# A change to a kernel

A Trainium2 kernel in Tile for eight cores. Each change is traced through the code before it is run; then its result is given, and at the end why.

## The inputs

From the reference program:

~~~python
D_MODEL = 2048
BATCH = 1
SEQ = 256
DEPTH = 1
MIX_WIDTH = D_MODEL
POOL_WIDTH = MIX_WIDTH // 2
RWKV_WIDTH = MIX_WIDTH - POOL_WIDTH
POOL_WINDOWS = (2, 4, 8, 16)
N_POOL_GROUPS = len(POOL_WINDOWS)
POOL_GROUP = POOL_WIDTH // N_POOL_GROUPS
HEAD_SIZE = 64
N_RWKV_HEADS = RWKV_WIDTH // HEAD_SIZE
D_DECAY_LORA = 64
D_AAA_LORA = 64
D_MV_LORA = 32
D_GATE_LORA = 160
D_FF = 4 * D_MODEL
D_PLE = 256
NORM_EPS = 1e-6
GN_EPS = 64e-5
SHIFT_WIDTH = 3 * RWKV_WIDTH + D_DECAY_LORA + D_AAA_LORA + D_GATE_LORA
IN_WIDTH = POOL_WIDTH + SHIFT_WIDTH
kernel_name = "hymba_pool_rwkv7_hybrid"
_drawn_inputs = setup_float32
def setup_float32(seed: int = 0) -> dict:
    key = jax.random.key(0)
    ks = iter(jax.random.split(key, 40))
    f32 = jnp.float32
    def nrm(shape, scale):
        return jax.random.normal(next(ks), shape, f32) * scale
    def unif(shape, lo, hi):
        return jax.random.uniform(next(ks), shape, f32, minval=lo, maxval=hi)
    L, Lm1, D, R = DEPTH, DEPTH - 1, D_MODEL, RWKV_WIDTH
    return {
        "x": nrm((BATCH, SEQ, D), 1.0),
        "p": nrm((DEPTH, BATCH, SEQ, D_PLE), 1.0),
        "attn_norm": 1.0 + nrm((L, D), 0.02),
        "w_in": nrm((L, D, IN_WIDTH), D ** -0.5),
        "mu_shift": unif((L, SHIFT_WIDTH), 0.0, 1.0),
        "w_vres_dn": nrm((Lm1, D, D_MV_LORA), D ** -0.5),
        "mu_vres": unif((Lm1, D_MV_LORA), 0.0, 1.0),
        "v0": nrm((Lm1, R), 0.5),
        "v_up": nrm((Lm1, D_MV_LORA, R), D_MV_LORA ** -0.5),
        "pool_w": nrm((L, N_POOL_GROUPS, POOL_GROUP, POOL_GROUP), POOL_GROUP ** -0.5),
        "pool_scale": 0.5 + nrm((L, POOL_WIDTH), 0.1),
        "w0": unif((L, R), -4.0, 1.0),
        "w_up": nrm((L, D_DECAY_LORA, R), D_DECAY_LORA ** -0.5),
        "a0": nrm((L, R), 0.3),
        "a_up": nrm((L, D_AAA_LORA, R), D_AAA_LORA ** -0.5),
        "g_up": nrm((L, D_GATE_LORA, R), D_GATE_LORA ** -0.5),
        "k_k": 0.85 + nrm((L, R), 0.05),
        "k_a": 1.0 + nrm((L, R), 0.05),
        "r_k": nrm((L, N_RWKV_HEADS, HEAD_SIZE), 0.1),
        "gn_g": 1.0 + nrm((L, R), 0.02),
        "gn_b": nrm((L, R), 0.02),
        "w_out": nrm((L, MIX_WIDTH, D), MIX_WIDTH ** -0.5),
        "mlp_norm": 1.0 + nrm((L, D), 0.02),
        "w_ffn_up": nrm((L, D, D_FF), D ** -0.5),
        "w_ffn_down": nrm((L, D_FF, D), D_FF ** -0.5),
        "ple_norm": 1.0 + nrm((L, D), 0.02),
        "w_ple_gate": nrm((L, D, D), D ** -0.5),
        "w_ple_proj": nrm((L, D_PLE, D), D_PLE ** -0.5),
        "final_norm": 1.0 + nrm((D,), 0.02),
    }
def setup_float32(seed=0):
    import zlib
    import numpy as np
    out = dict(_drawn_inputs(seed))
    spreads = {}
    factors = {'attn_norm': 3.654,
     'k_k': 47.686,
     'k_a': 2.773,
     'gn_g': 155.484,
     'gn_b': 165.842,
     'mlp_norm': 10.407,
     'ple_norm': 200.0,
     'final_norm': 20.332,
     'p': 8.0,
     'pool_scale': 6.216,
     'w_ple_gate': 8.0,
     'w_ple_proj': 8.0}
    for name, (base, spread) in spreads.items():
        noise = np.random.default_rng([zlib.crc32(name.encode()), seed]).standard_normal(out[name].shape)
        drawn = base * np.exp(spread * noise) if base else spread * noise
        out[name] = __import__('jax').numpy.asarray(drawn.astype(out[name].dtype))
    for name, factor in factors.items():
        out[name] = (out[name] * factor).astype(out[name].dtype)
    return out
def setup_inputs():
    return {k: jnp.asarray(v).astype(jnp.bfloat16) for k, v in setup_float32(0).items()}
~~~

## The kernel

This version passes the check below. Parts that the changes do not touch are left out, as marked.

~~~python
import math
import ml_dtypes
import numpy as np
import concourse.bass as bass
from concourse import mybir
ALL = ("core_a", "core_b", "hbm")
AF = mybir.ActivationFunctionType
OP = mybir.AluOpType
BF = mybir.dt.bfloat16
F32 = mybir.dt.float32
def input_shard_spec():
    spec = {
        "w_out": (None, None, ALL),
        "w_ffn_up": (None, None, ALL),
        "w_ffn_down": (None, ALL, None),
        "w_ple_gate": (None, None, ALL),
        "w_ple_proj": (None, None, ALL),
        "pool_w": (None, ("core_a", "core_b"), None, "hbm"),
        "r_k": (None, ALL, None),
        "final_norm": (ALL,),
    }
    for n in ("pool_scale", "w0", "a0", "k_k", "k_a", "gn_g", "gn_b", "mlp_norm", "ple_norm"):
# ... lines 23 to 42 left out
_MN = ["us", "ui", "u16", "l16", "u32", "l32", "l64", "i64"]
def _const_pack():
    ms = _masks()
    ident = np.eye(128, dtype=np.float32)
    bo = np.kron(np.eye(2), np.ones((64, 64))).astype(np.float32)
    p = np.arange(128)
    blk4 = (p[:, None] // 4 == p[None, :] // 4).astype(np.float32)
    tm = (p[:, None] == 4 * np.arange(32)[None, :]).astype(np.float32)
    hsel = np.kron(np.eye(2), np.ones((64, 1))).astype(np.float32)
    parts = [ident, blk4, tm, hsel, bo, np.ones((128, 128), np.float32)] + [ms[n] for n in _MN]
    return np.concatenate(parts, 1).astype(ml_dtypes.bfloat16)
def _pool_mats():
    out = np.zeros((4, 256, 256), np.float32)
    for gi, win in enumerate((2, 4, 8, 16)):
        for t in range(256):
            lo = max(0, t - win + 1)
            out[gi, lo:t + 1, t] += 1.0 / min(t + 1, win)
            out[gi, t, t] -= 1.0
    return out.astype(ml_dtypes.bfloat16)
def _lora_coefs():
    co = np.zeros((288, 4), np.float32)
    co[0:64] = (0, 0, 1, 1)
    co[64:128] = (1, 0, 0, 1)
    co[128:] = (0, 0, 0.5, 0.5)
    return co.reshape(8, 36, 4)
def kernel(tc, ins, outs):
    nc = tc.nc
    G8 = [list(range(8))]
    NCH, C = 4, 64
    with tc.sbuf_pool(name="sb", bufs=1) as sb, tc.psum_pool(name="pp", bufs=1) as pp:
        cnt = [0]
        def T(shape, dt=BF, name=None, tag=None):
            cnt[0] += 1
            if name is None and tuple(shape)[1:] == (256,) and dt == F32:
                return sb.tile(shape, dt, name=f"t{cnt[0]}", tag="tf", bufs=7)
            if name is None and tuple(shape) == (128, 4, 64) and dt == BF:
                return sb.tile(shape, dt, name=f"t{cnt[0]}", tag="m4", bufs=16)
            if name is None and tuple(shape) == (128, 4, 128) and dt == F32:
                return sb.tile(shape, dt, name=f"t{cnt[0]}", tag="rl", bufs=2)
            if tag is not None:
                return sb.tile(shape, dt, name=name, tag=tag, bufs=1)
            return sb.tile(shape, dt, name=name or f"t{cnt[0]}")
        def PS(dt=F32):
            cnt[0] += 1
            t = pp.tile([128, 512], F32, name=f"ps{cnt[0]}", tag="ps", bufs=7)
            return t[:] if dt == F32 else t[:].bitcast(BF)
        V, A, PE = nc.vector, nc.scalar, nc.tensor
# ... lines 90 to 104 left out
        with tc.collective(replica_groups=G8, shared_outs=[s[:] for s in shared], sems=26) as cc, tc.manual_schedule():
            semi = [0]
            def send(dst, src, pat="R p f -> S p R f", kind="repeat"):
                i = semi[0]
                semi[0] += 1
                inc = cc.remote_dma_broadcast_einops(dst, src, remote_sem=cc.sems[i], **{kind: pat})
                cc.wait_inc(cc.sems[i], inc, acquire=[dst])
            x = ins["x"]
            w_in = ins["w_in"]
            SY = nc.sync
            GP = nc.gpsimd
# ... lines 116 to 119 left out
            NC_ = _const_pack().shape[1]
# ... lines 121 to 123 left out
            warm = sb.tile([128, 512], BF, name="warm", tag="rl", bufs=2)
# ... lines 125 to 131 left out
            def addrow(eng, sv, name, ap, n=1, w=128):
                o = nrow.get(id(sv), 0)
                rows[name] = (sv, o)
                eng.dma_start(out=sv[o:o + n, 0:w], in_=ap)
                nrow[id(sv)] = o + n
            xown = T([128, 512], name="xown")
            def xload(eng, q):
                eng.dma_start(out=xs[:, q], in_=xv[:, :, q * 512:(q + 1) * 512])
# ... lines 140 to 156 left out
            def lwd(src, o, i, lo, hi):
                SY.dma_start(out=lw[o:o + hi - lo, i, :], in_=src[lo:hi, :])
            ws = {}
            def wsec(nm, base, hf):
                if nm not in ws:
                    ws[nm] = {"k": x2w[:, 0], "r": x2w[:, 1]}.get(nm) if nm != "v" else T([128, 16, 128], name="wv", tag="wv")
                src = w_in[0, hf * 1024:(hf + 1) * 1024, bass.ds(psy * 128 + base, 128)]
                SY.dma_start(out=ws[nm][:, hf * 8:(hf + 1) * 8, :], in_=src.rearrange("(k p) c -> p k c", p=128))
            wp = T([128, 16, 256], name="wp", tag="wp")
            def wpd(q):
                src = w_in[0, q * 512:(q + 1) * 512, bass.ds((psy // 2) * 256, 256)]
                SY.dma_start(out=wp[:, q * 4:(q + 1) * 4, :], in_=src.rearrange("(k p) c -> p k c", p=128))
            wo = T([128, 16, 256], name="wo", tag="wo2")
            def wod(q):
                SY.dma_start(out=wo[:, q * 4:q * 4 + 4, :], in_=ins["w_out"][0, q * 512:(q + 1) * 512, :].rearrange("(k p) c -> p k c", p=128))
# ... lines 172 to 186 left out
            def wvd(q):
                src = w_in[0, q * 512:(q + 1) * 512, bass.ds(psy * 128 + 3072, 128)]
                SY.dma_start(out=gate_v[:, q * 4:(q + 1) * 4, :], in_=src.rearrange("(k p) c -> p k c", p=128))
# ... lines 190 to 197 left out
            def mb(n, k=2):
                return mk[n].unsqueeze(1).to_broadcast([128, k, 64])
            wps = pp.tile([128, 512], F32, name="wps", tag="wps", bufs=1)
            zer = T([128, 128], name="zer")
            V.memset(zer[:], 0.0)
            def keepwarm(n, w=4):
                for _ in range(n):
                    PE.matmul(wps[:, 0:w * 128], lhsT=zer[:], rhs=zer[:].unsqueeze(1).to_broadcast([128, w, 128]), start=True, stop=True)
# ... lines 206 to 219 left out
            def rsq(out, ssq, scale, eps, n, k=1):
                m = T([n, k], F32)
                V.tensor_scalar(m[:], ssq, scale, eps, OP.mult, OP.add)
                GP.tensor_tensor(out, m[:], nhalf[0:n, 0:k], OP.pow)
# ... lines 224 to 228 left out
            def zl_mm(q):
                for kt in range(4 * q, 4 * q + 4):
                    PE.matmul(zl_p[0:36, 0:256], lhsT=wl[:, kt, :], rhs=xT[:, kt, :], start=kt == 0, stop=kt == 15)
            rown = T([128, 1], F32, name="rown")
            an = T([128, 16], F32, name="an")
            blkf = sb.tile([128, 128], F32, name="blkf", tag="rl", bufs=2)
            identf = T([128, 128], F32, name="identf")
            tps = {}
            def xtr(q):
                tps[q] = [PS(BF).rearrange("p (k t) -> p k t", k=4) for _ in range(2)]
                for k in range(4):
                    for a in range(2):
                        PE.transpose(tps[q][k // 2][:, k % 2, a * 128:(a + 1) * 128], xs[:, q, a, k * 128:(k + 1) * 128], ident)
            def xev(q):
                for k in range(4):
                    kt = q * 4 + k
                    if k < 2:
                        V.tensor_scalar(xT[:, kt, :], tps[q][0][:, k, :], an[:, kt:kt + 1], None, OP.mult)
                    else:
                        A.activation(xT[:, kt, :], tps[q][1][:, k % 2, :], AF.Copy, scale=an[:, kt:kt + 1])
# ... lines 249 to 268 left out
            def unpack(sv, name, act=False):
                sv_p = PS(BF)
                PE.transpose(sv_p[:, 0:32], sv[:], ident[0:32, 0:32])
                sc = T([128, 32], F32, name=name)
                if act:
                    A.activation(sc[:], sv_p[:, 0:32], AF.Copy)
                else:
                    V.tensor_copy(sc[:], sv_p[:, 0:32])
                scs[id(sv)] = sc
            def col(n, j=0, p=128):
                sv, o = rows[n]
                return scs[id(sv)][0:p, o + j:o + j + 1]
# ... lines 281 to 291 left out
            def zmm(wt, n, zp, kts=range(16)):
                for kt in kts:
                    PE.matmul(zp[0:n, 0:256], lhsT=wt[:, kt, :], rhs=xT[:, kt, :], start=kt == 0, stop=kt == 15)
            def shift(nm, zp, n, mucol, outs_, deng, rbv=None):
                zc = zcs[nm]
                if zp is not None:
                    V.tensor_tensor(zc[:, 1:257], zp[0:n, 0:256], rb[0:n, :] if rbv is None else rbv, OP.mult)
                df = T([n, 256], F32)
                deng.tensor_tensor(df[:], zc[:, 0:256], zc[:, 1:257], OP.subtract)
                for o in outs_:
                    V.scalar_tensor_tensor(o, df[:], mucol, zc[:, 1:257], OP.mult, OP.add)
# ... lines 303 to 348 left out
            wpos = [0]
            def wuload(n):
                for i in range(wpos[0], min(wpos[0] + n, 16)):
                    cb, q = i // 4, i % 4
                    if i == wpos[0]:
                        V.memset(wu[0:1, q * 4, cb * 256:cb * 256 + 1], 0.0)
                    SY.dma_start(out=wu[:, q * 4:q * 4 + 4, cb * 256:cb * 256 + 256],
                                 in_=ins["w_ffn_up"][0, q * 512:(q + 1) * 512, cb * 256:cb * 256 + 256].rearrange("(k p) c -> p k c", p=128))
                wpos[0] += n
            unpack(svB, "scB", True)
            hw0, ha0, hka, omka = (T([128, 1], F32) for _ in range(4))
            GP.tensor_scalar(hw0[:], col("w0"), 0.5, None, OP.mult)
            GP.tensor_scalar(ha0[:], col("a0"), 0.5, None, OP.mult)
            GP.tensor_scalar(hka[:], col("ka"), 0.5, None, OP.mult)
            GP.tensor_scalar(omka[:], col("ka"), -0.5, 1.0, OP.mult, OP.add)
            k_ = T([128, 256], F32, name="k_")
            shift("k", None, 128, col("muk"), [k_[:]], V)
            kks = T([128, 256], name="kks", tag="kks")
            A.activation(kks[:], k_[:], AF.Square, scale=col("kk"))
            kk0 = T([128, 256], F32)
            V.tensor_scalar(kk0[:], k_[:], col("kk"), None, OP.mult)
            r_p = PS()
            zmm(ws["r"], 128, r_p)
            zr = zcs["r"]
            def lora(pairs, p, o):
                for n, (i, r) in enumerate(pairs):
                    PE.matmul(p[:, o:o + 256], lhsT=lw[:, i, :], rhs=lall[:, r, :], start=n == 0, stop=n == len(pairs) - 1)
# ... lines 376 to 383 left out
            rnt = T([128, 4], F32, name="rnt")
            GP.tensor_tensor(rnt[:], knm[:], nhalf[:], OP.pow)
            H2 = [slice(0, 128), slice(128, 256)]
            HS = (slice(0, 64), slice(64, 128))
            e5 = -0.5 * math.exp(-0.5)
            def F128(dt=F32):
                cnt[0] += 1
                return sb.tile([128, 128], dt, name=f"f{cnt[0]}", tag="f128", bufs=8)
            def M2(n=2, name=None, dt=BF):
                cnt[0] += 1
                if name:
                    return sb.tile([128, n, 64], dt, name=name)
                return sb.tile([128, n, 64], dt, name=f"m{cnt[0]}", tag=f"m2_{n}", bufs=18 if n == 2 else 8)
            def c2(ap):
                return ap.rearrange("p (c s) -> p c s", c=2)
            def PS3(n):
                return PS()[:, 0:64 * n].rearrange("p (c s) -> p c s", c=n)
            def mm4(out, lhsT, rhs, extra=()):
                for c in range(2):
                    for h in HS:
                        prs = [(lhsT, rhs), *extra]
                        for n, (l, r) in enumerate(prs):
                            PE.matmul(out(c)[h], lhsT=l(c)[h], rhs=r(c)[h], start=n == 0, stop=n == len(prs) - 1)
            def ch(t):
                return lambda c: t[:, c, :]
            fillers = []
            vz = []
            def vmm(kt):
                if kt == 0:
                    vz.append(PS())
                PE.matmul(vz[0][:, 0:256], lhsT=gate_v[:, kt, :], rhs=xT[:, kt, :], start=kt == 0, stop=kt == 15)
            for kt in range(16):
                fillers.append(lambda kt=kt: vmm(kt))
            zdt = T([128, 2, 2, 256], name="zdt", tag="pj")
            zpt, dT = zdt[:, 0], zdt[:, 1]
            rstd = T([128, 2], F32, name="rstd")
            qz = [None, None]
            def qmm(a, kt):
                if kt == 0:
                    qz[a] = PS()
                PE.matmul(qz[a][:, 0:256], lhsT=xT[:, kt, a * 128:(a + 1) * 128], rhs=wp[:, kt, :], start=kt == 0, stop=kt == 15)
                if kt == 15:
                    A.activation(zpt[:, a, :], qz[a][:, 0:256], AF.Copy, scale=rstd[:, a:a + 1])
            for a in range(2):
                for q in range(4):
                    for kt in range(4 * q, 4 * q + 4):
                        fillers.append(lambda a=a, kt=kt: qmm(a, kt))
            nfill = [0]
            def fill(n):
                for _ in range(n):
                    if nfill[0] < len(fillers):
                        fillers[nfill[0]]()
                        nfill[0] += 1
            wk = T([128, 8, 256], F32, name="wk", tag="xs")
            L, Ep, En, Ea, ta, km, r_, v_ = (wk[:, i, :] for i in range(8))
            at, rt, bt, kt_ = ([M2(2, f"{n}{h}") for h in range(2)] for n in ("at", "rt", "bt", "kt"))
            rtf, ktf, MrkT = ([M2(2, f"{n}{h}", F32) for h in range(2)] for n in ("rtf", "ktf", "MrkT"))
# ... lines 441 to 443 left out
            F = T([128, 3], F32, name="F")
# ... lines 445 to 448 left out
            for h in range(2):
                A.activation(ta[:, H2[h]], ua_p[:, 128 * h:128 * h + 128], AF.Tanh, bias=ha0[:], scale=0.5)
            Lcs, lds = [F128(), F128()], [F128(), F128()]
            def ldecay(h):
                sl = H2[h]
                V.tensor_scalar(lds[h][:], tws[h][:], e5, e5, OP.mult, OP.add)
                V.tensor_tensor_scan(L[:, sl], rmask[:, sl], lds[h][:], 0.0, OP.mult, OP.add)
            def lcen(h):
                Lh = L3[:, 2 * h:2 * h + 2, :]
                V.scalar_tensor_tensor(c2(Lcs[h][:]), Lh[:, :, 63:64].to_broadcast([128, 2, 64]), -0.5, Lh, OP.mult, OP.add)
                A.activation(En[:, H2[h]], Lcs[h][:], AF.Exp, scale=-1.0)
            def lprev(h):
                La = F128()
                V.tensor_tensor(La[:], Lcs[h][:], lds[h][:], OP.subtract)
                A.activation(Ea[:, H2[h]], La[:], AF.Exp)
            def mab_mm(h):
                pA = PS3(4)
                pa_[h] = pA
                mm4(lambda c: pA[:, c, :], ch(at[h]), ch(bt[h]))
                mm4(lambda c: pA[:, 2 + c, :], ch(bt[h]), ch(at[h]))
            pas = [T([128, 4, 64], name=f"pas{h}") for h in range(2)]
            def mab_mask(h):
                pA = pa_[h]
                A1[h], A1T[h] = M2(), M2()
                V.tensor_tensor(A1[h][:], pA[:, 0:2, :], mb("l16"), OP.mult)
                V.tensor_tensor(A1T[h][:], pA[:, 2:4, :], mb("u16"), OP.mult)
            def mab_pas(h):
                A.activation(pas[h][:], pa_[h], AF.Copy)
            def mab_i(h):
                IM[h], IMT[h] = M2(), M2()
                GP.tensor_tensor(IM[h][:], A1[h][:], mb("i64"), OP.add)
                GP.tensor_tensor(IMT[h][:], A1T[h][:], mb("i64"), OP.add)
            i64 = lambda c: mk["i64"]
            def pair(lx, rx, lz, rz, ex=None, ez=None, nf=0, act=False):
                p = PS3(4)
                o = M2(4)
                mm4(ch(p[:, 0:2]), ch(lx), ch(rx), extra=[(i64, ch(ex))] if ex is not None else ())
                mm4(ch(p[:, 2:4]), ch(lz), ch(rz), extra=[(i64, ch(ez))] if ez is not None else ())
                if ex is not None or act:
                    A.activation(o[:], p, AF.Copy)
                else:
                    V.tensor_copy(o[:], p)
                fill(nf)
                return o[:, 0:2], o[:, 2:4]
            B2, B2T, B4, B4T, B8, B8T, P1, P1T, P2, P2T = ([None, None] for _ in range(10))
            def stB2(h, nf):
                B2[h], B2T[h] = pair(A1T[h], A1[h], A1[h], A1T[h], nf=nf, act=True)
            def stB4(h, nf):
                B4[h], B4T[h] = pair(B2T[h], B2[h], B2[h], B2T[h])
                P1[h], P1T[h] = pair(IMT[h], B2[h], IM[h], B2T[h], IM[h], IMT[h], nf=nf)
            def stB8(h, nf):
                B8[h], B8T[h] = pair(B4T[h], B4[h], B4[h], B4T[h])
                P2[h], P2T[h] = pair(P1T[h], B4[h], P1[h], B4T[h], P1[h], P1T[h], nf=nf)
            def stX(h, nf):
                X[h], Z[h] = pair(P2T[h], B8[h], P2[h], B8T[h], P2[h], P2T[h], nf=nf)
            qs, p2 = [F128(), F128()], [F128(), F128()]
            rnx = T([128, 4, 64], name="rnx")
            rnx2 = rnx[:].rearrange("p x j -> p (x j)")
            def lab_q(h):
                V.scalar_tensor_tensor(qs[h][:], ta[:, H2[h]], 1.0, kk0[:, H2[h]], OP.add, OP.mult)
            def lab_e(h):
                V.scalar_tensor_tensor(qs[h][:], qs[h][:], 0.5, En[:, H2[h]], OP.mult, OP.mult)
            def lab_p(h):
                GP.tensor_tensor(p2[h][:], kk0[:, H2[h]], Ea[:, H2[h]], OP.mult)
            def lab(h):
                V.tensor_tensor(bt[h][:], c2(qs[h][:]), c2(rn_p[:, H2[h]]), OP.mult)
                V.scalar_tensor_tensor(at[h][:], c2(p2[h][:]), -1.0, c2(rn_p[:, H2[h]]), OP.mult, OP.mult)
            rdf = T([128, 256], F32)
            junk = T([128, 128], name="junk")
            gbias = T([128, 1], F32, name="gbias")
            gs = T([128, 256], F32, name="gs")
            G1 = T([128, 256], F32, name="G1")
            def k_act(h):
                sl = H2[h]
                km1s[h] = F128()
                A.activation(km1s[h][:], ta[:, sl], AF.Identity, scale=hka[:], bias=omka[:])
            def k_pool(h):
                sl = H2[h]
                GP.tensor_tensor(km[:, sl], km1s[h][:], k_[:, sl], OP.mult)
                GP.tensor_tensor(ktf[h][:], c2(km[:, sl]), c2(En[:, sl]), OP.mult)
                GP.tensor_copy(kt_[h][:], ktf[h][:])
            def ep(h):
                A.activation(Ep[:, H2[h]], Lcs[h][:], AF.Exp)
            def o_masks(h):
                O32[h], O32T[h], O64[h] = M2(), M2(), M2()
                GP.tensor_tensor(O32[h][:], pas[h][:, 0:2, :], mb("l32"), OP.mult)
                GP.tensor_tensor(O32T[h][:], pas[h][:, 2:4, :], mb("u32"), OP.mult)
                GP.tensor_tensor(O64[h][:], pas[h][:, 0:2, :], mb("l64"), OP.mult)
            km1s = [None, None]
            T2, T1 = [None, None], [None, None]
            def stT(h, nf):
                T2[h], T1[h] = pair(O32T[h], X[h], O32[h], Z[h], nf=nf, act=True)
            def stX2(h, nf):
                X[h], Z[h] = pair(Z[h], T2[h], X[h], T1[h], X[h], Z[h], nf=nf)
            vbk = [T([128, 3, 2, 64], name=f"vbk{h}") for h in range(2)]
            vtf = [T([128, 2, 64], F32, name=f"vtf{h}") for h in range(2)]
            WA = [T([128, 2, 2, 64], name=f"WA{h}") for h in range(2)]
# ... lines 546 to 550 left out
            def mak_mm(h):
                pKs[h] = PS3(2)
                mm4(ch(pKs[h]), ch(kt_[h]), ch(at[h]))
            def mak(h):
                MakT[h] = M2()
                V.tensor_tensor(MakT[h][:], pKs[h], mb("us"), OP.mult)
            def tok(h):
                tk_p = PS(BF)[:, 0:384].rearrange("p (m c s) -> p m c s", m=3, c=2)
                for m, src in enumerate((bt[h], kt_[h], at[h])):
                    for c in range(2):
                        for hh in HS:
                            PE.transpose(tk_p[hh, m, c, :], src[hh, c, :], ident[hh, hh])
                A.activation(vbk[h][:, 0:2], tk_p[:, 0:2], AF.Copy)
                A.activation(WA[h][:, :, 1, :], tk_p[:, 2], AF.Copy)
            def tokv(h):
                vt_p = PS3(2)
                vh = c2(v_[:, H2[h]])
                for c in range(2):
                    for hh in HS:
                        PE.transpose(vt_p[hh, c, :], vh[hh, c, :], identf[hh, hh])
                A.activation(vbk[h][:, 2], vt_p, AF.Copy)
                A.activation(vtf[h][:], vt_p, AF.Copy)
            def stW(h):
                pW = PS3(2)
                mm4(ch(pW), ch(MakT[h]), Vt[h])
                A.activation(WA[h][:, :, 0, :], pW, AF.Copy)
            pRs = [None, None]
            def stR(h):
                pR = pRs[h] = PS3(4)
                mm4(lambda c: pR[:, c, :], ch(bt[h]), ch(rt[h]))
                mm4(lambda c: pR[:, 2 + c, :], ch(ktf[h]), ch(rtf[h]))
            def stRm(h):
                pR = pRs[h]
                MrbT[h] = M2()
                V.tensor_tensor(MrbT[h][:], pR[:, 0:2, :], mb("ui"), OP.mult)
                V.tensor_tensor(MrkT[h][:], pR[:, 2:4, :], mb("ui"), OP.mult)
            T64, Z64 = [None, None], [None, None]
            def stT64(h):
                pT1 = PS3(2)
                mm4(ch(pT1), ch(O64[h]), ch(Z[h]))
                T64[h] = M2()
                V.tensor_copy(T64[h][:], pT1)
            def stZ64(h):
                pZ = PS3(2)
                mm4(ch(pZ), ch(X[h]), ch(T64[h]), extra=[(i64, ch(Z[h]))])
                Z64[h] = M2()
                V.tensor_copy(Z64[h][:], pZ)
# ... lines 598 to 600 left out
            def brs(h):
                GP.tensor_tensor(br[:, H2[h]], r_[:, H2[h]], km[:, H2[h]], OP.mult)
                GP.tensor_tensor(vg[:, H2[h]], v_[:, H2[h]], gs[:, H2[h]], OP.mult)
            bos = [None, None]
            def bo(h):
                bos[h] = PS()
                PE.matmul(bos[h][:, 0:128], lhsT=brk[:], rhs=br[:, H2[h]], start=True, stop=True)
            def a2(h):
                V.tensor_tensor(A2[:, H2[h]], bos[h][:, 0:128], vg[:, H2[h]], OP.mult)
                V.tensor_tensor(A2[:, H2[h]], A2[:, H2[h]], gbg[:, H2[h]], OP.add)
            po = T([128, 256], name="po")
            def pool_d(h):
                d_p = PS()
                for m in range(2):
                    for a in range(h + 1):
                        PE.matmul(d_p[:, m * 128:(m + 1) * 128], lhsT=zpt[:, a, m * 128:(m + 1) * 128], rhs=pm[:, a, H2[h]], start=a == 0, stop=a == h)
                A.activation(dT[:, :, H2[h]], d_p[:, 0:256].rearrange("p (m t) -> p m t", m=2), AF.Copy)
            def pool_o(h):
                po_p = PS()
                for m in range(2):
                    PE.matmul(po_p[:, 0:128], lhsT=pw[:, m, :], rhs=dT[:, m, H2[h]], start=m == 0, stop=m == 1)
                A.activation(po[:, H2[h]], po_p[:, 0:128], AF.Copy, scale=col("psc"))
                send(poolall[:, :, H2[h]], po[:, H2[h]])
            Uv, Ua, PT, RT = ([None, None] for _ in range(4))
            def stU(h):
                pU = PS()[:, 0:256].rearrange("p (c x s) -> p c x s", c=2, x=2)
                mm4(lambda c: pU[:, c, :, :], ch(Z64[h]), lambda c: WA[h][:, c, :, :])
                Uv[h], Ua[h] = M2(), M2()
                V.tensor_copy(Ua[h][:], pU[:, :, 1, :])
                A.activation(Uv[h][:], pU[:, :, 0, :], AF.Copy)
            def stP(h):
                pP = PS3(4)
                mm4(lambda c: pP[:, c, :], ch(Ua[h]), Bt[h])
                mm4(lambda c: pP[:, 2 + c, :], ch(Ua[h]), ch(MrbT[h]))
                PT[h], RT[h] = M2(), M2()
                V.tensor_tensor(PT[h][:], pP[:, 0:2, :], mb("i64"), OP.add)
                V.tensor_tensor(RT[h][:], pP[:, 2:4, :], rtf[h][:], OP.add)
            mixs = [T([128, 128], name=f"mix{h}") for h in range(2)]
            mv = T([128, 4, 2], F32, name="mv")
# ... lines 640 to 642 left out
            def state(c):
                h, i = c // 2, c % 2
                S = Ss[-1]
                s_p = PS()
                for hh in HS:
                    prs = [(Bt[h](i), Uv[h][:, i, :]), (Kt[h](i), Vt[h](i))] + ([(PT[h][:, i, :], S[:])] if S is not None else [])
                    for n, (l, r) in enumerate(prs):
                        PE.matmul(s_p[hh, 0:64], lhsT=l[hh], rhs=r[hh], start=n == 0, stop=n == len(prs) - 1)
                Sn = T([128, 64], name=f"S{c}")
                A.activation(Sn[:], s_p[:, 0:64], AF.Copy, scale=F[:, c:c + 1])
                Ss.append(Sn)
            def outp(c):
                h, i = c // 2, c % 2
                S = Ss[c]
                y_p = PS()
                for hh in HS:
                    prs = [(MrkT[h][:, i, :], vtf[h][:, i, :]), (MrbT[h][:, i, :], Uv[h][:, i, :])] + ([(RT[h][:, i, :], S[:])] if S is not None else [])
                    for n, (l, r) in enumerate(prs):
                        PE.matmul(y_p[hh, 0:64], lhsT=l[hh], rhs=r[hh], start=n == 0, stop=n == len(prs) - 1)
                V.bn_stats(st[:, c, :], y_p[:, 0:64])
                V.bn_aggr(mv[:, c, :], st[:, c, :])
                ys.append(y_p)
# ... lines 665 to 667 left out
            def gn_rs(c, n):
                rsq(rs[:, c:c + n], mv[:, c:c + n, 1], 1.0, 64e-5, 128, n)
            def mix_y(c):
                V.tensor_scalar(yn[:, c, :], ys[c][:, 0:64], mv[:, c, 0:1], rs[:, c:c + 1], OP.subtract, OP.mult)
                if yts[c // 2] is None:
                    yts[c // 2] = PS()
                for hh in HS:
                    PE.transpose(yts[c // 2][hh, (c % 2) * 64:(c % 2) * 64 + 64], yn[hh, c, :], identf[hh, hh])
            def mixout(hf):
                my = F128()
                V.tensor_tensor(my[:], yts[hf][:, 0:128], G1[:, H2[hf]], OP.mult)
                V.tensor_tensor(mixs[hf][:], my[:], A2[:, H2[hf]], OP.add)
                send(rwall[hf][:], mixs[hf][:])
            x1 = T([128, 2, 256], F32, name="x1")
            sq1 = T([128, 2, 256], name="sq1")
            x1g = [T([128, 2, 128], name=f"x1g{h}") for h in range(2)]
            wos = [[None, None], [None, None]]
            def wo_a(hf):
                tsl = slice(hf * 128, hf * 128 + 128)
                for j in range(2):
                    wos[hf][j] = PS()
                    PE.matmul(wos[hf][j][:, 0:128], lhsT=xo[:, hf, j * 128:(j + 1) * 128], rhs=ident, start=True, stop=False)
                    for R in range(8):
                        PE.matmul(wos[hf][j][:, 0:128], lhsT=wo[:, R, j * 128:(j + 1) * 128], rhs=poolall[:, R, tsl], start=False, stop=False)
            def wo_b(hf):
                tsl = slice(hf * 128, hf * 128 + 128)
                for j in range(2):
                    o_p = wos[hf][j]
                    for R in range(8):
                        PE.matmul(o_p[:, 0:128], lhsT=wo[:, 8 + R, j * 128:(j + 1) * 128], rhs=rwall[hf][:, R, :], start=False, stop=R == 7)
                    A.activation(x1g[hf][:, j, :], o_p[:, 0:128], AF.Copy, scale=col("mn", j))
                    if hf == 0:
                        send(x1all[hf][:, :, j * 128:(j + 1) * 128], x1g[hf][:, j, :])
                if hf == 1:
                    send(x1all[hf], x1g[hf][:].rearrange("p j t -> p (j t)"))
                for j in range(2):
                    V.tensor_copy(x1[:, j, tsl], wos[hf][j][:, 0:128])
            def wo_sq(hf):
                tsl = slice(hf * 128, hf * 128 + 128)
                A.activation(sq1[:, :, tsl], x1[:, :, tsl], AF.Square)
            pT = T([128, 2, 256], name="pT")
            pj = T([128, 2, 256], F32, name="pj")
            def pt_mm():
                pT_p = PS(BF).rearrange("p (j t) -> p j t", j=4)
                for j in range(2):
                    for a in range(2):
                        PE.transpose(pT_p[:, j, a * 128:(a + 1) * 128], pt[:, a, j * 128:(j + 1) * 128], ident)
                A.activation(pT[:], pT_p[:, 0:2, :], AF.Copy)
            def pj_mm():
                for a in range(2):
                    pj_p = PS()
                    for j in range(2):
                        PE.matmul(pj_p[:, 0:256], lhsT=pT[:, j, a * 128:(a + 1) * 128], rhs=wj[:, j, :], start=j == 0, stop=j == 1)
                    A.activation(pj[:, a, :], pj_p[:, 0:256], AF.Copy, scale=0.5)
            wd = T([128, 8, 2048], name="wd")
            wg = T([128, 16, 256], name="wg", tag="wp")
            dpos = [0]
            def wdload(n):
                for cb in range(dpos[0], min(dpos[0] + n, 8)):
                    if cb == dpos[0]:
                        V.memset(wd[0:1, 0, cb * 256:cb * 256 + 1], 0.0)
                    SY.dma_start(out=wd[:, :, cb * 256:cb * 256 + 256],
                                 in_=ins["w_ffn_down"][0, :, cb * 256:cb * 256 + 256].rearrange("(k p) c -> p k c", p=128))
                dpos[0] += n
            def wgload():
                for hf in range(4):
                    SY.dma_start(out=wg[:, hf * 4:hf * 4 + 4, :], in_=ins["w_ple_gate"][0, hf * 512:(hf + 1) * 512, :].rearrange("(k p) c -> p k c", p=128))
            def ssq1_a():
                s1_p = PS()
                for j in range(2):
                    PE.matmul(s1_p[0:1, 0:256], lhsT=ones[:, 0:1], rhs=sq1[:, j, :], start=j == 0, stop=j == 1)
                s1 = T([1, 256], F32)
                A.activation(s1[:], s1_p[0:1, 0:256], AF.Copy)
                send(sq1all[:], s1[:], "R p f -> S (R p) f")
            r2b = T([128, 256], F32, name="r2b")
            def ssq1_b():
                s1b_p = PS()
                PE.matmul(s1b_p[:, 0:256], lhsT=onesf[0:8, :], rhs=sq1all[:], start=True, stop=True)
                V.tensor_scalar(r2b[:], s1b_p[:, 0:256], 1.0 / 2048, 1e-6, OP.mult, OP.add)
                V.reciprocal(r2b[:], r2b[:])
            ldecay(0)
            lcen(0)
            V.tensor_copy(rnx[:], rnt[:].unsqueeze(2).to_broadcast([128, 4, 64]))
            lprev(0)
            lab_q(0)
            V.tensor_scalar(lds[1][:], tws[1][:], e5, e5, OP.mult, OP.add)
            lab_e(0)
            V.tensor_tensor(p2[0][:], kk0[:, H2[0]], Ea[:, H2[0]], OP.mult)
            k_act(0)
            ep(0)
            k_act(1)
            k_pool(0)
            GP.tensor_tensor(qs[1][:], ta[:, H2[1]], kk0[:, H2[1]], OP.mult)
            GP.tensor_tensor(qs[1][:], qs[1][:], kk0[:, H2[1]], OP.add)
            fill(4)
            g_p = PS()
            lora([(5, 3), (6, 4), (7, 5), (8, 6), (9, 7)], g_p, 0)
            for i in range(5, 10):
                PE.matmul(g_p[:, 256:257], lhsT=lw[:, i, :], rhs=halfs[0:36, :], start=i == 5, stop=i == 9)
            rn_p = PS()
            for a in range(2):
                PE.matmul(rn_p[:, a * 128:(a + 1) * 128], lhsT=rnx2[:, a * 128:(a + 1) * 128], rhs=ident, start=True, stop=True)
            fill(8)
            lab(0)
            V.tensor_tensor_scan(L[:, H2[1]], rmask[:, H2[1]], lds[1][:], 0.0, OP.mult, OP.add)
            mab_mm(0)
            fill(4)
            mab_mask(0)
            mab_pas(0)
            mab_i(0)
            V.tensor_tensor(zr[:, 1:257], r_p[:, 0:256], rb[:], OP.mult)
            lcen(1)
            stB2(0, 3)
            for a in range(2):
                V.scalar_tensor_tensor(junk[:], identf[:], 1.0, rb[:, a * 128:(a + 1) * 128], OP.mult, OP.mult, accum_out=rstd[:, a:a + 1])
            V.tensor_tensor(zcs["v"][:, 1:257], vz[0][:, 0:256], rb[:], OP.mult)
            stB4(0, 3)
            V.tensor_tensor(rdf[:], zr[:, 0:256], zr[:, 1:257], OP.subtract)
            o_masks(0)
            stB8(0, 0)
            shift("v", None, 128, col("muv"), [v_], V)
            mak_mm(0)
            fill(3)
            V.scalar_tensor_tensor(r_, rdf[:], col("mur"), zr[:, 1:257], OP.mult, OP.add)
            stX(0, 3)
            V.tensor_tensor(rtf[0][:], c2(r_[:, H2[0]]), c2(Ep[:, H2[0]]), OP.mult)
            GP.tensor_copy(rt[0][:], rtf[0][:])
            mak(0)
            lprev(1)
            lab_p(1)
            lab_e(1)
            stT(0, 0)
            tok(0)
            tokv(0)
            wuload(9)
            k_pool(1)
            stX2(0, 0)
            lab(1)
            stW(0)
            stR(0)
            stT64(0)
            stRm(0)
            fill(3)
            unpack(svC, "scC", True)
            ep(1)
            A.activation(gbias[:], g_p[:, 256:257], AF.Copy)
            A.activation(gs[:], g_p[:, 0:256], AF.Identity, bias=gbias[:])
            GP.tensor_scalar(brk[:], bones, col("rk"), None, OP.mult)
            brs(0)
            stZ64(0)
            V.tensor_tensor(Fs[:].unsqueeze(2), L3[:, 0:3, 63:64], L3[:, 1:4, 63:64], OP.add)
            A.activation(F[:], Fs[:], AF.Exp, scale=0.5)
            fill(4)
            stU(0)
            pool_d(0)
            fill(2)
            stP(0)
            mab_mm(1)
            state(0)
            mab_mask(1)
            mab_pas(1)
            mab_i(1)
            bo(0)
            outp(0)
            gn_rs(0, 1)
            fill(1)
            outp(1)
            pool_o(0)
            A.activation(G1[:], gs[:], AF.Copy, scale=col("gg"))
            A.activation(gbg[:], gs[:], AF.Copy, scale=col("gb"))
            gn_rs(1, 1)
            stB2(1, 0)
            state(1)
            a2(0)
            o_masks(1)
            fill(8)
            mix_y(0)
            mix_y(1)
            mixout(0)
            stB4(1, 0)
            wuload(2)
            V.tensor_tensor(rtf[1][:], c2(r_[:, H2[1]]), c2(Ep[:, H2[1]]), OP.mult)
            GP.tensor_copy(rt[1][:], rtf[1][:])
            brs(1)
            mak_mm(1)
            wo_a(0)
            stB8(1, 0)
            mak(1)
            tok(1)
            tokv(1)
            stX(1, 0)
            fill(2)
            wo_b(0)
            stR(1)
            stRm(1)
            stW(1)
            stT(1, 0)
            wuload(5)
            fill(100)
            bo(1)
            a2(1)
            stX2(1, 0)
            pool_d(1)
            pt_mm()
            stT64(1)
            wo_sq(0)
            pj_mm()
            pool_o(1)
            stZ64(1)
            dsw = T([128, 2, 2, 8, 128], name="dsw", tag="wo2")
            dsend = [[dsw[:, h, j] for j in range(2)] for h in range(2)]
            hTw = T([128, 2, 8, 128], name="hTw", tag="wv")
            hfs = [hTw[:, h] for h in range(2)]
            u_ps = {}
            def upg(hf, f4, f, g):
                if f == 0 and g == 0:
                    u_ps[hf, f4] = PS().rearrange("p (f t) -> p f t", f=4)
                u_p = u_ps[hf, f4]
                ft = f4 * 4 + f
                for n in range(4 * g, 4 * g + 4):
                    kt = 2 * (n % 8) + n // 8
                    PE.matmul(u_p[:, f, :], lhsT=wu[:, kt, ft * 128:(ft + 1) * 128],
                              rhs=x1all[hf][:, kt // 2, (kt % 2) * 128:(kt % 2) * 128 + 128], start=n == 0, stop=n == 15)
                if f == 3 and g == 3:
                    rl = T([128, 4, 128], F32)
                    A.activation(rl[:], u_p, AF.Relu)
                    V.tensor_tensor(hfs[hf][:, f4 * 4:f4 * 4 + 4, :], rl[:], rl[:], OP.mult)
            groups = [(hf, f4, f, g) for hf in range(2) for f4 in range(2) for f in range(4) for g in range(4)]
            gpos = [0]
            def ff(n):
                for k in groups[gpos[0]:gpos[0] + n]:
                    upg(*k)
                gpos[0] += n
            keepwarm(1, 2)
            ff(1)
            stU(1)
            ff(2)
            stP(1)
            ff(2)
            state(2)
            outp(2)
            gn_rs(2, 1)
            wdload(1)
            ff(2)
            outp(3)
            gn_rs(3, 1)
            ff(6)
            mix_y(2)
            mix_y(3)
            ff(2)
            mixout(1)
            wdload(1)
            tw = T([128, 8, 256], F32, name="tw", tag="xs")
            x1h, x1l = (tw[:, i, :].bitcast(BF).rearrange("p (j t) -> p j t", j=2) for i in range(2))
            x2 = tw[:, 2:4, :]
            def x1hl():
                GP.tensor_copy(x1h, x1[:])
                GP.tensor_tensor(x1l, x1[:], x1h, OP.subtract)
            wo_a(1)
            ff(5)
            wo_b(1)
            wo_sq(1)
            wdload(6)
            wgload()
            x1hl()
            ff(4)
            ssq1_a()
            ff(100)
            ssq1_b()
            def down(hf, j, d0, n):
                hT = hfs[hf]
                dn_p = PS().rearrange("p (f t) -> p f t", f=4)
                for dd in range(n):
                    mt = (d0 + dd) * 2 + j
                    for ft in range(8):
                        PE.matmul(dn_p[:, dd, :], lhsT=wd[:, ft, mt * 128:(mt + 1) * 128], rhs=hT[:, ft, :], start=ft == 0, stop=ft == 7)
                V.tensor_tensor(dsend[hf][j][:, d0:d0 + n, :], dn_p[:, 0:n, :],
                                r2b[:, hf * 128:hf * 128 + 128].unsqueeze(1).to_broadcast([128, n, 128]), OP.mult)
            def a2a(hf, j):
                send(dall[hf][j], dsend[hf][j], "R p S f -> S p R f", "rearrange")
            sq2 = tw[:, 6, :].bitcast(BF).rearrange("p (h j t) -> p h j t", h=2, j=2)
            def x2copy(hf, j):
                tsl = slice(hf * 128, hf * 128 + 128)
                V.tensor_copy(x2[:, j, tsl], rps[hf, j][:, 0:128])
# ... lines 952 to 968 left out
            def s2mm(hf):
                tsl = slice(hf * 128, hf * 128 + 128)
                s2_p = PS()
                for j in range(2):
                    PE.matmul(s2_p[:, 0:1], lhsT=sq2[:, hf, j, :], rhs=ones[:, 0:1], start=j == 0, stop=j == 1)
                s2 = T([128, 1], F32)
                A.activation(s2[:], s2_p[:, 0:1], AF.Copy)
                send(sq2all[hf][:], s2[:])
            def xtmm(hf):
                tsl = slice(hf * 128, hf * 128 + 128)
                xt_p = PS()
                for j in range(2):
                    PE.matmul(xt_p[:, j * 128:(j + 1) * 128], lhsT=x2[:, j, tsl], rhs=identf[:], is_transpose=True, start=True, stop=True)
                V.tensor_tensor(pjx[:, hf, :], xt_p[:, 0:256], pj[:, hf, :], OP.add)
            hr2 = [None, None]
            gts = [None, None]
            def gate_r(hf):
                s2s = T([128, 1], F32)
                V.tensor_reduce(s2s[:], sq2all[hf][:].rearrange("p r f -> p (r f)"), mybir.AxisListType.X, OP.add)
                hr2[hf] = T([128, 1], F32, name=f"hr2{hf}")
                rsq(hr2[hf][:], s2s[:], 4.0 / 2048, 4e-6, 128)
            def gate_mm(hf, j, rs=range(8)):
                if gts[hf] is None:
                    gts[hf] = PS()
                for R in rs:
                    PE.matmul(gts[hf][:, 0:256], lhsT=x2all[hf][j][:, R, :], rhs=wg[:, 2 * R + j, :], start=j == 0 and R == 0, stop=j == 1 and R == 7)
            tgs = [None, None]
            def gate_t(hf):
                tgs[hf] = T([128, 256], F32)
                A.activation(tgs[hf][:], gts[hf][:, 0:256], AF.Tanh, scale=hr2[hf][:])
            fins = [T([128, 256], name=f"fin{hf}") for hf in range(2)]
            s3ps = [T([128, 1], F32, name=f"s3p{hf}") for hf in range(2)]
            def final_x(hf):
                x3 = T([128, 256], F32)
                fin = fins[hf]
                jk = T([128, 256])
                for fn in (lambda o: V.tensor_tensor(x3[:, o], tgs[hf][:, o], pj[:, hf, o], OP.mult),
                           lambda o: V.tensor_tensor(x3[:, o], x3[:, o], pjx[:, hf, o], OP.add),
                           lambda o: V.tensor_tensor(fin[:, o], x3[:, o], fnb[:, o], OP.mult)):
                    for q in range(2):
                        fn(slice(q * 128, q * 128 + 128))
                A.activation(jk[:], x3[:], AF.Square, accum_out=s3ps[hf][:])
            def final_s(hf):
                if hf == 0:
                    send(s3all[0][:], s3ps[0][:])
                    send(finall[0][:], fins[0][:])
                else:
                    send(finall[1][:, :, 0:128], fins[1][:, 0:128])
                    send(s3all[1][:], s3ps[1][:])
                    send(finall[1][:, :, 128:256], fins[1][:, 128:256])
            obw = T([128, 2, 8, 256], name="obw", tag="wo2")
            r3s = [T([128, 1], F32, name=f"r3{h}") for h in range(2)]
            def final_r(hf):
                s3 = T([128, 1], F32)
                V.tensor_reduce(s3[:], s3all[hf][:].rearrange("p r f -> p (r f)"), mybir.AxisListType.X, OP.add)
                rsq(r3s[hf][:], s3[:], 1.0 / 2048, 1e-6, 128)
            def final_o(hf):
                ob = obw[:, hf]
                for lo, hi, eng in ((0, 3, nc.sync), (6, 8, nc.scalar), (3, 6, nc.sync)):
                    if lo == 6:
                        A.activation(ob[:, lo:hi], finall[hf][:, lo:hi, :], AF.Copy, scale=r3s[hf][:])
                    else:
                        V.tensor_scalar(ob[:, lo:hi], finall[hf][:, lo:hi, :], r3s[hf][:], None, OP.mult)
                    eng.dma_start(out=outs[0][0, hf * 128:(hf + 1) * 128, lo * 256:hi * 256], in_=ob[:, lo:hi].rearrange("p r f -> p (r f)"))
# ... lines 1033 to 1072 left out
~~~

## The check

Each version is built for the chip and then run in the instruction-level simulator with its race detector on. The run must end, and the outputs must be finite and agree with the reference within bounds. A version can fail by a data race, a semaphore race, a deadlock, NaN or inf, wrong values, a read of memory that it has not written, or a refusal by the build. The simulator fills memory that was never written with NaN and refuses most reads of bytes that still belong to an earlier tile. Tile gives a tile its slot at its first write; tiles of one tag take their slots in the order in which the code first writes them, while other ready work may be reordered; a deadlock over slots is found when the kernel is built.

## Change 1, to the kernel above

~~~diff
--- before.py
+++ after.py
@@ -607,6 +607,7 @@
                 PE.matmul(bos[h][:, 0:128], lhsT=brk[:], rhs=br[:, H2[h]], start=True, stop=True)
             def a2(h):
                 V.tensor_tensor(A2[:, H2[h]], bos[h][:, 0:128], vg[:, H2[h]], OP.mult)
+            def a2b(h):
                 V.tensor_tensor(A2[:, H2[h]], A2[:, H2[h]], gbg[:, H2[h]], OP.add)
             po = T([128, 256], name="po")
             def pool_d(h):
@@ -757,8 +758,6 @@
             ep(0)
             k_act(1)
             k_pool(0)
-            GP.tensor_tensor(qs[1][:], ta[:, H2[1]], kk0[:, H2[1]], OP.mult)
-            GP.tensor_tensor(qs[1][:], qs[1][:], kk0[:, H2[1]], OP.add)
             fill(4)
             g_p = PS()
             lora([(5, 3), (6, 4), (7, 5), (8, 6), (9, 7)], g_p, 0)
@@ -775,6 +774,8 @@
             mab_mask(0)
             mab_pas(0)
             mab_i(0)
+            GP.tensor_tensor(qs[1][:], ta[:, H2[1]], kk0[:, H2[1]], OP.mult)
+            GP.tensor_tensor(qs[1][:], qs[1][:], kk0[:, H2[1]], OP.add)
             V.tensor_tensor(zr[:, 1:257], r_p[:, 0:256], rb[:], OP.mult)
             lcen(1)
             stB2(0, 3)
@@ -793,19 +794,20 @@
             V.tensor_tensor(rtf[0][:], c2(r_[:, H2[0]]), c2(Ep[:, H2[0]]), OP.mult)
             GP.tensor_copy(rt[0][:], rtf[0][:])
             mak(0)
-            lprev(1)
-            lab_p(1)
-            lab_e(1)
             stT(0, 0)
             tok(0)
             tokv(0)
+            fill(1)
             wuload(9)
+            stX2(0, 0)
+            lprev(1)
+            lab_p(1)
             k_pool(1)
-            stX2(0, 0)
-            lab(1)
+            lab_e(1)
             stW(0)
             stR(0)
             stT64(0)
+            lab(1)
             stRm(0)
             fill(3)
             unpack(svC, "scC", True)
@@ -817,9 +819,8 @@
             stZ64(0)
             V.tensor_tensor(Fs[:].unsqueeze(2), L3[:, 0:3, 63:64], L3[:, 1:4, 63:64], OP.add)
             A.activation(F[:], Fs[:], AF.Exp, scale=0.5)
-            fill(4)
+            fill(3)
             stU(0)
-            pool_d(0)
             fill(2)
             stP(0)
             mab_mm(1)
@@ -828,21 +829,24 @@
             mab_pas(1)
             mab_i(1)
             bo(0)
+            pool_d(0)
             outp(0)
             gn_rs(0, 1)
+            a2(0)
+            outp(1)
             fill(1)
-            outp(1)
             pool_o(0)
             A.activation(G1[:], gs[:], AF.Copy, scale=col("gg"))
             A.activation(gbg[:], gs[:], AF.Copy, scale=col("gb"))
             gn_rs(1, 1)
             stB2(1, 0)
             state(1)
-            a2(0)
+            pt_mm()
             o_masks(1)
-            fill(8)
+            fill(6)
             mix_y(0)
             mix_y(1)
+            a2b(0)
             mixout(0)
             stB4(1, 0)
             wuload(2)
@@ -850,30 +854,27 @@
             GP.tensor_copy(rt[1][:], rtf[1][:])
             brs(1)
             mak_mm(1)
+            pj_mm()
             wo_a(0)
             stB8(1, 0)
             mak(1)
             tok(1)
+            wo_b(0)
             tokv(1)
             stX(1, 0)
-            fill(2)
-            wo_b(0)
+            wuload(5)
+            fill(3)
             stR(1)
             stRm(1)
             stW(1)
             stT(1, 0)
-            wuload(5)
-            fill(100)
+            fill(3)
             bo(1)
             a2(1)
-            stX2(1, 0)
+            a2b(1)
+            stX2(1, 100)
             pool_d(1)
-            pt_mm()
-            stT64(1)
-            wo_sq(0)
-            pj_mm()
-            pool_o(1)
-            stZ64(1)
+            keepwarm(1, 2)
             dsw = T([128, 2, 2, 8, 128], name="dsw", tag="wo2")
             dsend = [[dsw[:, h, j] for j in range(2)] for h in range(2)]
             hTw = T([128, 2, 8, 128], name="hTw", tag="wv")
@@ -898,8 +899,12 @@
                 for k in groups[gpos[0]:gpos[0] + n]:
                     upg(*k)
                 gpos[0] += n
-            keepwarm(1, 2)
-            ff(1)
+            stT64(1)
+            wo_sq(0)
+            ff(2)
+            pool_o(1)
+            stZ64(1)
+            ff(2)
             stU(1)
             ff(2)
             stP(1)
@@ -911,10 +916,10 @@
             ff(2)
             outp(3)
             gn_rs(3, 1)
-            ff(6)
+            ff(5)
             mix_y(2)
             mix_y(3)
-            ff(2)
+            ff(3)
             mixout(1)
             wdload(1)
             tw = T([128, 8, 256], F32, name="tw", tag="xs")
@@ -924,13 +929,13 @@
                 GP.tensor_copy(x1h, x1[:])
                 GP.tensor_tensor(x1l, x1[:], x1h, OP.subtract)
             wo_a(1)
-            ff(5)
+            ff(4)
             wo_b(1)
             wo_sq(1)
             wdload(6)
             wgload()
             x1hl()
-            ff(4)
+            ff(6)
             ssq1_a()
             ff(100)
             ssq1_b()
~~~

### Trace

1. The hunks, in order.
 - `a2` keeps only the product from `bos[h]`; new `a2b` adds `gbg` in place in `A2`.
 - Two GP writes of `qs[1]` (tag `f128`) move from before `fill(4)` to after `mab_i(0)`.
 - `lprev(1)`, `lab_p(1)`, `lab_e(1)`, `k_pool(1)`, `lab(1)` move later, so `rn_p` holds its PSUM bank longer. A `fill(1)` comes in.
 - `fill(4)` becomes `fill(3)`; `pool_d(0)` moves after `bo(0)`; `a2(0)` moves before `outp(1)`.
 - `pt_mm()` goes after `state(1)`, `fill(8)` becomes `fill(6)`, and `a2b(0)` precedes `mixout(0)`.
 - `pj_mm()` goes before `wo_a(0)`; `wo_b(0)` before `tokv(1)`; `wuload(5)` and the fills move; `stX2(1, 0)` becomes `stX2(1, 100)`.
 - `stT64(1)`, `wo_sq(0)`, `pool_o(1)`, `stZ64(1)` interleave with `ff`; later `ff` counts change.

2. `a2(0)` reads `bos[0]` and `vg`; `bo(0)` and `brs(0)` precede it. Is `gbg` written before its read? `A.activation(gbg[:], ...)` precedes `a2b(0)`, and `mixout(0)` follows both. For h=1, `brs(1)`, `bo(1)`, `a2(1)`, `a2b(1)` stand in that order. Closed.

3. `qs[1]`: both GP inputs, `ta` and `kk0`, are SBUF, which GpSimd may read. The later reader `lab_e(1)` also needs `En` from `lcen(1)`, issued earlier. `lab_p(1)` needs `Ea`, written by `lprev(1)` just before it. `k_pool(1)` needs `km1s[1]` and `En`, both earlier. `lab(1)` precedes `mab_mm(1)`, the first printed reader of `at[1]` and `bt[1]`. Closed.

4. `f128` has eight slots. At `lprev(1)` the live tiles are at most `lds[1]`, `Lcs[1]`, `km1s[1]`, `qs[1]`, `La`, and then `p2[1]`: six. Closed.

5. Fillers: 16 for `vmm` plus 2 × 16 for `qmm` gives 48. The new cumulative counts are 4, 12, 16, 19 (`stB2`), 22, 25, 28 (`stX`), 29, 32, 35, 37.
 - `vz[0]` is read at 19, above 16.
 - `zpt[:, 0]` is written by filler 32, and `pool_d(0)` now runs at 37.
 - Next come 38, 44 after `fill(6)`, 47 after `fill(3)`, and 48 after the next `fill(3)`. Filler 48 writes `zpt[:, 1]`, and `pool_d(1)` comes after it.
 
 Every `zpt` read follows its write. `pj_mm()`, however, is issued at count 44, four fillers before the last `zpt` write.

6. PSUM, seven `ps` banks. At `stT64(0)` the live set is `g_p`, `rn_p`, `qz[0]`, `pW`, `pR`, `pT1`: at most six. Around `outp(1)` it is `qz[1]`, two `y_p`, and transient banks such as `bos[0]` or `po_p`. At `wo_a(0)` it is `qz[1]`, `pKs[1]`, two `wos`, with one bank for the following pair. `pj_p` takes two transient banks, provided that its evacuations can run. This leads to the destination of those evacuations.

7. Where does `pj` live? `pj = T([128, 2, 256], F32, name="pj")` matches none of the special cases in `T`: its name is not None and its tag is None. It reaches `sb.tile(shape, dt, name=name or ...)` without a tag. The default tag comes from the name, so it is "pj", in a pool of `bufs=1`. The other user is `zdt = T([128, 2, 2, 256], name="zdt", tag="pj")`, with `bufs=1` as well. Sizes per partition are 2·256·4 = 2048 bytes and 2·2·256·2 = 2048 bytes. One slot therefore serves `zdt`, which holds `zpt` and `dT`, and then `pj`.

8. Is that compatible with the old order? There `fill(100)` and `pool_d(1)` preceded `pj_mm()`, so all ScalarE writes of `zdt` were already ahead of the first write of `pj`. Only the `pool_o(1)` matmuls, which read `dT`, remained. They are on TensorE and do not need the `pj` activation, so ScalarE could wait for them and then take the slot. With enough free banks this wait is satisfiable.

9. The new order on ScalarE runs:
 - `pool_d(0)` writes `dT[:, :, 0:128]`, and `pool_o(0)` has its `dT` read on TensorE.
 - `pj_mm()` issues `A.activation(pj[:, 0, :], ...)`, the first write of `pj`. It must wait until `zdt` is released.
 - Later, filler 48 issues `A.activation(zpt[:, a, :], qz[a][:, 0:256], ...)` with a=1.
 - Later still, `pool_d(1)` issues `A.activation(dT[:, :, H2[1]], ...)`.
 
 The release of `zdt` needs the last two, and both stand behind the `pj` activation on the same engine, inside `tc.manual_schedule()`. The manual schedule keeps ScalarE's instructions in the order written, so the blocked activation cannot be passed there. ScalarE waits for its own later instructions, a cycle independent of timing.

10. Could this instead be an overwrite of `zdt`? `pj` gets its slot only after the accessors of the former tile release it, so the outcome is a circular wait. Could the scheduler postpone the `pj` activation past filler 48? The kernel asks for a manual schedule. A reordering of ScalarE work, or a tag assignment unlike step 7, would break the cycle.

11. Remaining places.
 - `pt_mm` reads `pt` and `ident`, and `pj_mm` reads `wj`; their loads are left out.
 - Sends keep the order `pool_o(0)`, `mixout(0)`, `wo_b(0)` twice, `pool_o(1)`, `mixout(1)`, so the semaphore indices from `semi` are unchanged.
 - `wuload` totals 9+2+5 = 16 before any `ff`.
 - `ff` before `wo_b(1)` sums to 2+2+2+2+2+5+3+4 = 22, below group 32, where `x1all[1]` is first read; the following `ff(6)` reaches 28. `ff(100)` finishes the 64.
 - `wo_b(0)` comes after `mixout(0)` and `wo_a(0)`. Closed.

12. The reads, counts and PSUM banks hold. The fault met first is the one-slot tag "pj": `pj` is first written at filler count 44, while ScalarE still owes `zdt` the write of filler 48 and that of `pool_d(1)`. The forecast is a deadlock over the slot, found when the kernel is built. The remaining doubt is whether the default tag and the manual order act as in steps 7 and 9.

Verdict before the run: it deadlocks (chance of passing: 27 in 100).

### Result

The version deadlocked.

~~~text
concourse.bass_interp.DeadlockException: Deadlock detected!
Tile pj_476 (needed by I-995, InstActivation from kernel.py::722) is waiting for a slot of tag 'pj' (without tag= or offset=, a tile's tag is its name) of pool 'sb' (bufs=1); all of that tag's slots are held by zdt_412.
Tile ps245_1091 (needed by I-1092, InstMatmult from kernel.py::570) is waiting for a slot of tag 'ps' of pool 'pp' (bufs=7); all of that tag's slots are held by ps199_808, ps235_992, ps236_996, ps237_1000, ps238_1010, ps241_1031, ps244_1052.
If the tiles on a line above must be live at the same time, raise bufs= for their tag or give some of them another tag.
Core 0, ins I-999, InstActivation from kernel.py::722 deadlocked waiting for instruction I-995, InstActivation from kernel.py::722 to start in instruction I-999
Core 0, ins I-1049, InstActivation from kernel.py::488 deadlocked waiting for instruction I-999, InstActivation from kernel.py::722 to start in instruction I-1049
Core 0, ins I-1065, InstActivation from kernel.py::563 deadlocked waiting for instruction I-1049, InstActivation from kernel.py::488 to start in instruction I-1065
Core 0, ins I-1066, InstActivation from kernel.py::564 deadlocked waiting for instruction I-1065, InstActivation from kernel.py::563 to start in instruction I-1066
Core 0, ins I-1075, InstActivation from kernel.py::699 deadlocked waiting for instruction I-1066, InstActivation from kernel.py::564 to start in instruction I-1075
Core 0, ins I-1076, InstRemoteDMABroadcastHostgenTriggerAnt from kernel.py::110 deadlocked waiting for instruction I-1075, InstActivation from kernel.py::699 to complete in instruction I-1076
Core 0, ins I-1077, InstRemoteWaitInc from kernel.py::111 deadlocked waiting for instruction I-1076, InstRemoteDMABroadcastHostgenTriggerAnt from kernel.py::110 to complete in instruction I-1077
[cut]
~~~

## Trying a fix

Steps 7 to 9 found it: `pj_476` is `pj`, `zdt_412` is `zdt`, tag 'pj', `bufs=1`. I-995 and I-999 (line 722) are the evacuations in `pj_mm()`, and the line on `ps245_1091` follows from that stall. `pj_mm()` must follow the last use of `zdt`, in `pool_o(1)`; a separate tag would need 2048 more bytes per partition.

~~~diff
--- before.py
+++ after.py
@@ -855,5 +855,4 @@
             brs(1)
             mak_mm(1)
-            pj_mm()
             wo_a(0)
             stB8(1, 0)
@@ -904,4 +903,5 @@
             ff(2)
             pool_o(1)
+            pj_mm()
             stZ64(1)
             ff(2)
~~~

Filler 48, `pool_d(1)` and the `dT` reads of `pool_o(1)` now all precede the first write of `pj`, so the slot can be released. The two `pj_p` banks are taken beside one open `u_ps` bank and short-lived ones, well below seven. SBUF totals and send order stay the same. `wj` is needed about as late as in the passing kernel, before any write of `hTw` or `dsw`. A fault hidden behind the deadlock remains possible. Chance of passing: 87 in 100.

The patched version was refused by the build.

~~~text
(Matmult: I-711)Source Kernel "test_kernel:timed_kernel"File "kernel.py",line 570 [INTERNAL_ERROR] [NCC_IBIR151] PSUM partition on transpose matrix multiplication outputs must be 0, got partition 64 instead! - Please open a support ticket at https:/issues/new. You may also be able to obtain more information using the 'XLA_IR_DEBUG' and 'XLA_HLO_DEBUG' environment variables.
~~~

### A second try, on top of the first

The first fault is gone: no line names tag 'pj', and the build now goes further. NCC_IBIR151 refuses I-711 at line 570. Counted from lines 563 and 564, the two copies in `tok`, line 570 is `PE.transpose(vt_p[hh, c, :], vh[hh, c, :], identf[hh, hh])` in `tokv`. For `HS[1]` its output starts at PSUM partition 64, where, as the message puts it, this transpose must start at 0. Neither the change nor the first patch touches this line, and the passing kernel has it too; why it is refused only now does not show in the printed code. A repair can fill partitions 64 to 127 without transpose mode. An ordinary matmul with the identity as `rhs` computes the same and keeps `mm4`'s placement. `tok` and `mix_y` write transposes at partition 64 as well; they get the same form, `tok` with an F32 bank.

~~~diff
--- before.py
+++ after.py
@@ -556,9 +556,9 @@
                 V.tensor_tensor(MakT[h][:], pKs[h], mb("us"), OP.mult)
             def tok(h):
-                tk_p = PS(BF)[:, 0:384].rearrange("p (m c s) -> p m c s", m=3, c=2)
+                tk_p = PS()[:, 0:384].rearrange("p (m c s) -> p m c s", m=3, c=2)
                 for m, src in enumerate((bt[h], kt_[h], at[h])):
                     for c in range(2):
                         for hh in HS:
-                            PE.transpose(tk_p[hh, m, c, :], src[hh, c, :], ident[hh, hh])
+                            PE.matmul(tk_p[hh, m, c, :], lhsT=src[hh, c, :], rhs=ident[hh, hh], start=True, stop=True)
                 A.activation(vbk[h][:, 0:2], tk_p[:, 0:2], AF.Copy)
                 A.activation(WA[h][:, :, 1, :], tk_p[:, 2], AF.Copy)
@@ -568,5 +568,5 @@
                 for c in range(2):
                     for hh in HS:
-                        PE.transpose(vt_p[hh, c, :], vh[hh, c, :], identf[hh, hh])
+                        PE.matmul(vt_p[hh, c, :], lhsT=vh[hh, c, :], rhs=identf[hh, hh], start=True, stop=True)
                 A.activation(vbk[h][:, 2], vt_p, AF.Copy)
                 A.activation(vtf[h][:], vt_p, AF.Copy)
@@ -674,5 +674,5 @@
                     yts[c // 2] = PS()
                 for hh in HS:
-                    PE.transpose(yts[c // 2][hh, (c % 2) * 64:(c % 2) * 64 + 64], yn[hh, c, :], identf[hh, hh])
+                    PE.matmul(yts[c // 2][hh, (c % 2) * 64:(c % 2) * 64 + 64], lhsT=yn[hh, c, :], rhs=identf[hh, hh], start=True, stop=True)
             def mixout(hf):
                 my = F128()
~~~

No printed transpose writes from partition 64 any more. Ordinary matmuls from partition 64 already stand in `mm4`, in F32 too. `tk_p` needs 384 F32 columns of 512, so the bank count holds. Each group starts and stops at once, so a later `start=True` costs no data. The identity product is exact for bf16 and close for F32. The doubt is that the refusal's trigger is unexplained, and that `yn`, declared in left-out lines, is only likely F32. Chance of passing: 77 in 100.

The patched version passed the check.

The run confirms both steps together; it was not made on a chip. The patch cures the slot cycle, giving up the early place of `pj_mm()`. "must follow the last use of `zdt`" is too strong: the first kernel has `pj_mm()` before `pool_o(1)`; it must follow the activation of `pool_d(1)`. The starting kernel passes with all three transposes, so a general ban is unproven, as is each hunk in `tok` and `mix_y`. That `yn` is F32 is a guess.

## Why change 1 failed

A tile's slot passes on only after every access of the earlier tile on it. An in-order engine must therefore not meet the new tile's first write ahead of its own remaining work on the old one. The message states that a name serves as tag; `tc.manual_schedule()` keeps ScalarE's work in the order written.

In the first kernel `fill(100)` and `pool_d(1)` stood ahead of `pj_mm()`. Only `pool_o(1)`'s TensorE reads remained, and they need nothing from the blocked activation.

The build's later refusal is separate. Its message allows a transpose to write only from PSUM partition 0. Yet the starting kernel holds the same `PE.transpose` lines, with outputs at partition 64, and passes. So something not printed decides when the refusal applies. An ordinary matmul with the identity computes the transpose outside transpose mode, and the version with that form stayed within the bounds of the check.

On a chip. The build stops while the instructions are being ordered, so no program exists and nothing reaches a chip.

The trace in hindsight. Steps 7 to 9 decided it: the default tag, the one slot, and the later `zdt` writes on ScalarE. The recount confirms fillers 4, 12, 16, 19, 22, 25, 28, 29, 32, 35, 37, 38, 44, 47, 48; both tiles at 2048 bytes; and 22 `ff` groups before `wo_b(1)`.

The result settles the doubts of steps 10 and 12: the tag is the name, and the `pj` activation is not postponed. Step 6's condition, "provided that its evacuations can run", is the one that failed, so the full `ps` banks are a consequence. The loads of `pt` and `wj` in step 11 rest on left-out lines; the patched version, which keeps `pt_mm()` early, passed.

The trace did not name the refusal of a transpose. The build showed it only once the deadlock was gone.

To carry over. When a change moves the first write of a tile earlier, find every tile of its tag, counting an untagged tile's name as its tag. With one slot, check that no remaining access of the earlier tile is queued behind that first write on the same in-order engine, or waits through another engine for work that is, filler closures included. With more slots, check the same for the tiles that hold them all.
